# A change to a kernel

A Trainium2 kernel in raw Bass. Each change is traced through the code before it is run; then its result is given, and at the end why.

## The inputs

From the reference program:

~~~python
D_MODEL = 1024
BATCH = 1
SEQ = 512
DEPTH = 1
HG_HEADS = 8
HG_HEAD_DIM = 128
HG_WIDTH = HG_HEADS * HG_HEAD_DIM
HG_CHUNK = 64
LRU_WIDTH = D_MODEL
LRU_HEADS = 8
LRU_HEAD_DIM = LRU_WIDTH // LRU_HEADS
LRU_CONV = 4
LRU_C = 8.0
CONV_WIDTH = D_MODEL
CONV_KERNEL = 31
N_BRANCH = 3
D_FF = 2816
MIX_COLS = (4 * HG_WIDTH) + (2 * LRU_WIDTH) + (2 * CONV_WIDTH) + (N_BRANCH * D_MODEL)
_first_inputs = first_inputs
_narrow_inputs = first_inputs
GRID_W = 64
CTX_LEN = 256
A_HEADS = 8
A_HEAD_DIM = 64
D_A = A_HEADS * A_HEAD_DIM
LORA_W = 64
LORA_A = 64
LORA_G = 128
B_HEADS = 8
B_HEAD_DIM = 64
D_B = B_HEADS * B_HEAD_DIM
WIN_H = 8
WIN_W = 16
N_EXPERTS = 16
N_GROUPS = 4
EXPERTS_PER_GROUP = N_EXPERTS // N_GROUPS
TOP_K = 2
D_EXPERT = 512
RMS_EPS = 1e-6
GN_EPS = 64e-5
IN_SPLITS = (D_A, D_A, D_A, 2 * LORA_W, 2 * LORA_A, LORA_G, D_B, D_B, D_B, D_MODEL, D_MODEL)
IN_COLS = sum(IN_SPLITS)
IN_OFFSETS = tuple(int(o) for o in np.cumsum(IN_SPLITS)[:-1])
def setup_inputs(seed=0):
    out = dict(first_inputs(seed))
    for name, value in second_inputs(seed + 1).items():
        if name != "x":
            out[name + "_2"] = value
    return out
def setup_inputs(seed=0):
    import zlib
    import numpy as np
    out = dict(_drawn_inputs(seed))
    spreads = {}
    factors = {'cv_dw_b': 3.132,
     'cv_ln_g': 4.837,
     'cv_ln_b': 4.827,
     'ctx_2': 8.0,
     'c_ctx_2': 8.0,
     'mod_b_2': 8.0,
     'norm1_g_2': 8.0,
     'norm2_g_2': 37.686,
     'rw_w0_2': 43.512,
     'rw_w_lora_b_2': 64.0,
     'rw_a0_2': 64.0,
     'rw_a_lora_b_2': 64.0,
     'rw_k_k_2': 64.0,
     'rw_k_a_2': 64.0,
     'rw_r_k_2': 3.138,
     'rw_ln_g_2': 64.0,
     'rw_ln_b_2': 64.0,
     'na_q_g_2': 8.0,
     'na_k_g_2': 8.0,
     'na_rpb_2': 8.0,
     'proj_b_2': 7.306,
     'router_bias_2': 8.0}
    for name, (base, spread) in spreads.items():
        noise = np.random.default_rng([zlib.crc32(name.encode()), seed]).standard_normal(out[name].shape)
        drawn = base * np.exp(spread * noise) if base else spread * noise
        out[name] = jnp.asarray(drawn.astype(out[name].dtype))
    for name, factor in factors.items():
        out[name] = (out[name] * factor).astype(out[name].dtype)
    return out
~~~

## The kernel

This version passes the check below. Parts that the changes do not touch are left out, as marked.

~~~python
from contextlib import ExitStack
import numpy as np
import concourse.bass as bass
from concourse import mybir
ALU = mybir.AluOpType
ACT = mybir.ActivationFunctionType
AX = mybir.AxisListType
F32 = mybir.dt.float32
U32 = mybir.dt.uint32
F32R = mybir.dt.float32r
P = 128
T = 512
TC = 256
TA = T + TC
D = 1024
DT = D // P
FF = 2816
FT = FF // P
HEADS = 8
SLAB = 8
RING = 4
E = 16
DE = 512
NB = 23
SLOTS = NB * P
LEVELS = (64, 32, 16, 8, 4, 2, 1)
CONV = 31
PAR = [
    ("norm_ffn1", DT), ("norm_mix", DT), ("norm_ffn2", DT), ("norm_final", DT), ("norm1", DT), ("norm2", DT),
# ... lines 30 to 36 stand in the diff
for _n, _c in PAR:
    PAR_AT[_n] = _at
    _at += _c
# ... lines 40 to 46 stand in the diff
for _n, _c in PARTS:
    SLAB_AT[_n] = _at
    _at += _c
N_SLABS = _at
SPLIT_AT = {}
_at = 0
for _n, _c in PARTS:
    if _n in ("ffn1_in", "ffn1_out", "hv0", "hq0", "hv1", "hgrn", "lru", "ffn2_in", "ffn2_out", "merge", "mix_out", "in2", "v2", "gates", "proj", "out2"):
        SPLIT_AT[_n] = _at
        _at += _c
class Steps:
    def __init__(self, sem, names, base=0):
        self.sem, self.names, self.base = sem, names.split(), base
        assert len(set(self.names)) == len(self.names)
    def at(self, unit, name):
        return unit * len(self.names) + (self.base + self.names.index(name) + 1)
    def end(self, units):
        return self.base + units * len(self.names)
class Order:
    def __init__(self, sem, marks):
        self.sem = sem
        self.value = {mark: n + 1 for n, mark in enumerate(marks)}
        assert len(self.value) == len(marks)
    def at(self, name, unit):
# ... lines 71 to 77 stand in the diff
            return ctx.enter_context(nc.sbuf_tensor(name, shape, dt))
        def sem(name):
            return ctx.enter_context(nc.semaphore(name))
        place = {}
        def both_types(name, shape):
            at = (nc.sbuf_base + 31) // 32 * 32
            plain = sb(name, shape)
            place[name] = at
            return plain, nc.alloc_sbuf_tensor_at(name + "_r", shape, F32R, offset=at)
        ring, ring_r = both_types("ring", [P, RING, SLAB, P])
        resid, resid_r = both_types("resid", [P, DT, T])
        xn, xn_r = both_types("xn", [P, DT, T])
        pv = sb("pv", [P, NPAR])
        negpv = sb("negpv", [P, 1])
        ones = sb("ones", [P, P])
        ident = sb("ident", [P, P])
# ... lines 94 to 99 left out
        std = sb("std", [P, T])
        scr = sb("scr", [P, 32])
        mem_at = (nc.sbuf_base + 31) // 32 * 32
        mem = sb("mem", [P, 69 * T])
        def part_of_mem(name, first, shape, dt=F32R):
# ... lines 105 to 119 left out
        psum = ctx.enter_context(nc.psum_tensor("psum", [P, 8, T], F32))
        def col(name, i=0, n=1):
            a = PAR_AT[name]
            return pv[:, a + i:a + i + n] if isinstance(i, int) else pv[:, bass.ds(i + a, n)]
        slab_in = [sem(f"slab_in{r}") for r in range(RING)]
        slab_used = sem("slab_used")
        x_in = sem("x_in")
# ... lines 127 to 130 left out
        sq_ready = sem("sq_ready")
# ... lines 132 to 134 left out
        xn_ready = sem("xn_ready")
        resid_ready = sem("resid_ready")
# ... lines 137 to 145 left out
        hid_ready = sem("hid_ready")
# ... lines 147 to 151 left out
        def use_slab(pe, part, j, i=0, per=0):
            s, v = slab(part, j, i, per)
            pe.wait_ge(slab_in[s], v)
            return ring[:, s, :, :]
        def f(ap):
            return ap.bitcast(F32)
        def split_hi(act, part, j, i=0, per=0):
            w = use_slab(act, part, j, i, per)
            act.activation(WHI.get(part, whi)[:, (SLAB_AT[part] + j) % RING, :, :], w, ACT.Copy).then_inc(w_hi, 1)
# ... lines 161 to 173 left out
        def x_hi_act(act, norms, xh):
            for j in range(DT):
                act.wait_ge(xn_ready, DT * norms + j + 1)
                act.activation(xh[:, j, :], xn[:, j, :], ACT.Copy).then_inc(x_hi, 1)
        def x_lo_tile(dve, name, xh, j):
            dve.wait_ge(x_hi, INPUT_AT[name] + j + 1)
            dve.tensor_tensor(xn_r[:, j, :], xn[:, j, :], f(xh[:, j, :]), ALU.subtract).then_inc(x_lo, 1)
        def start_pool(pool):
            pool.memset(ones[:, :], 1.0).then_inc(const_ready, 1)
            pool.memset(ident[:, :], 0.0).then_inc(const_ready, 1)
# ... lines 184 to 210 left out
        def start_sync(sp):
            sp.dma_start(pv[:, :], par).then_inc(par_in, 16)
            sp.dma_start(resid[:, :, :], x_t).then_inc(x_in, 16)
        def stream_sync(sp):
            for r in range(RING):
                sp.dma_start(ring[:, r, :, :], stream[r]).then_inc(slab_in[r], 16)
            last = N_SLABS // RING * RING
            with sp.Fori(1, last // RING) as i:
                for r in range(RING):
                    sp.wait_ge(slab_used, i * RING + (r + 1 - RING))
                    sp.dma_start(ring[:, r, :, :], stream[i * RING + r]).then_inc(slab_in[r], 16)
            for g in range(last, N_SLABS):
                sp.wait_ge(slab_used, g + 1 - RING)
                sp.dma_start(ring[:, g % RING, :, :], stream[g]).then_inc(slab_in[g % RING], 16)
# ... lines 225 to 232 left out
        def start_dve(dve):
# ... lines 234 to 241 left out
            step(dve.reciprocal(lb[:, 1, :], lb[:, 0, :]).then_inc(v.sem, 1), "smx")
# ... lines 243 to 251 left out
            step(dve.reciprocal(scr[:, 24:32], scr[:, 0:8]).then_inc(v.sem, 1), "sp0")
# ... lines 253 to 259 left out
        def root(act, n):
            act.preload_act_table_set("natural_log_exp_and_others")
            act.wait_ge(sum_ready, n + 1)
            act.activation(std[:, :], psum[:, NORM_BANK[n], :], ACT.Ln, bias=eps[:, 0:1], scale=1.0 / D).then_inc(std_ready, 1)
            act.wait_ge(std_ready, n + 1)
            act.activation(std[:, :], std[:, :], ACT.Exp, scale=-0.5).then_inc(rstd_ready, 1)
        def norm_act(act, n, updates, ready=None, before=None):
            if not updates:
                act.wait_ge(x_in, 16)
                act.wait_ge(const_ready, N_CONST)
            for j in range(DT):
                if before is not None:
                    before(j)
                if updates:
                    act.wait_ge(ready or resid_ready, updates - DT + j + 1)
                act.activation(xn[:, j, :], resid[:, j, :], ACT.Square).then_inc(sq_ready, 1)
            root(act, n)
        def norm_sum(pe, n, j):
            pe.wait_ge(sq_ready, DT * n + j + 1)
            ins = pe.matmul(psum[:, NORM_BANK[n], :], ones[:, :], xn[:, j, :], start=j == 0, stop=j == DT - 1)
# ... lines 280 to 286 left out
        def norm_dve(dve, n, gain, target, xh=None, name=None):
            dve.wait_ge(rstd_ready, n + 1)
            for j in range(DT):
                dve.scalar_tensor_tensor(target[:, j, :], resid[:, j, :], col(gain, j), std[:, :],
                                         ALU.mult, ALU.mult).then_inc(xn_ready, 1)
                if xh is not None and j >= 2:
                    x_lo_tile(dve, name, xh, j - 2)
# ... lines 294 to 299 stand in the diff
            with pe.Fori(0, FT // 2) as i:
                for half in range(2):
                    pe.wait_ge(hid_ready, 2 * i + (base + half + 1))
                    for b in range(2):
                        w = use_split(pe, part, 2 * half + b, i, 4)
                        for k in range(DT):
                            if half == 0 and b == 0:
                                pe.wait_ge(x_lo, INPUT_AT[f"ffn{n + 1}"] + k + 1)
                            ins = product(pe, psum[:, 2 * half + b, :], w, k, ffn_xh[:, k, :], xn_r[:, k, :],
                                          k == 0, k == DT - 1)
                        ins.then_inc(slab_used, 1)
            part = f"ffn{n + 1}_out"
            def out_slab(k, j, i, per, start, stop):
# ... lines 313 to 315 left out
                ins.then_inc(slab_used, 1)
            pe.wait_ge(hid_ready, 2 + base + FT)
# ... lines 318 to 324 left out
            for m in range(DT):
                for k in (FT - 2, FT - 1):
                    w = use_split(pe, part, k)
                    ins = product(pe, psum[:, m, :], w, m, hid_hi[:, k, :], hid_lo[:, k, :], False, k == FT - 1)
                    if m == DT - 1:
                        ins.then_inc(slab_used, 1)
# ... lines 331 to 336 left out
        def ffn_act(act, n):
            base = n * FT
            part = f"ffn{n + 1}_in"
            split_hi(act, part, 0)
            split_hi(act, part, 1)
            x_hi_act(act, 2 * n, ffn_xh)
            with act.Fori(0, FT // 2) as i:
                for half in range(2):
                    split_hi(act, part, 2 * half + 2, i, 4)
                    split_hi(act, part, 2 * half + 3, i, 4)
                    act.wait_ge(slab_used, i * 4 + (SLAB_AT[part] + 2 * half + 2))
                    act.wait_ge(hid_ready, 2 * i + (base + half + 1))
# ... lines 349 to 357 stand in the diff
                for j in range(4):
                    split_lo(pool, part, j, i, 4)
            for j in range(3 * FT // 4 * 4, 3 * FT):
                split_lo(pool, part, j)
        def ffn_dve(dve, n):
            base = n * FT
            with dve.Fori(0, FT // 2) as i:
                for half in range(2):
                    dve.wait_ge(sig_ready, 2 * i + (base + half + 1))
                    dve.tensor_tensor(gu[:, half, :], gu[:, half, :], psum[:, 2 * half, :], ALU.mult).then_inc(sg_ready, 1)
                    dve.wait_ge(sg_ready, 2 * i + (base + half + 1))
                    dve.tensor_tensor(gu[:, half, :], gu[:, half, :], psum[:, 2 * half + 1, :], ALU.mult).then_inc(hraw_ready, 1)
# ... lines 370 to 375 stand in the diff
                else:
                    dve.wait_ge(slab_used, SLAB_AT[f"ffn{n + 1}_out"] + FT)
                dve.scalar_tensor_tensor(resid[:, m, :], psum[:, m, :], 0.5, resid[:, m, :],
                                         ALU.mult, ALU.add).then_inc(resid_ready, 1)
# ... lines 380 to 386 left out
        hval = mem[:, 8 * T:16 * T].rearrange("p (c d) -> p c d", c=4)
# ... lines 388 to 408 left out
        def hgrn_pool(pool):
            pool.dma_start(vb, vbias).then_inc(vb_in, 16)
            pool.memset(zero_row[:, :], 0.0).then_inc(zero_ready, 1)
            pool.wait_ge(zero_ready, 1)
            pool.dma_start(xs_dram.rearrange("(b p) d -> p b d", p=P),
                           zero_row[:, :].unsqueeze(1).to_broadcast([P, NB + 1, D])).then_inc(xs_zeroed, 16)
            pool.wait_ge(resid_ready, DT)
            for j in range(3):
                split_lo(pool, "hq0", j)
            pool.dma_start(spill, resid[:, :, :]).then_inc(mix_spilled, 16)
# ... lines 419 to 428 left out
        def hgrn_product(pe, bank, h, n):
# ... lines 430 to 434 left out
            ins.then_inc(slab_used, 1)
# ... lines 436 to 444 left out
        def hgrn_values(pe, g):
            for s in range(4):
# ... lines 447 to 458 left out
                ins.then_inc(slab_used, 1)
        def proj_done(eng, h, n):
            part, j = head_slab(h, n - 1)
            eng.wait_ge(slab_used, SLAB_AT[part] + j + 1)
# ... lines 463 to 523 left out
        def hgrn_act(act):
# ... lines 525 to 527 left out
            def query(h, count):
                proj_done(act, h, 1)
                act.wait_ge(hi.sem, hi.at(h - 1, "s7"))
                act.activation(hq, psum[:, 0, :], ACT.Sigmoid, bias=b(0, h)).then_inc(s, count)
            def gate(h, count):
                proj_done(act, h, 2)
                act.wait_ge(hv.sem, hv.at(h - 2, "y2"))
                act.activation(hgl[h % 2], psum[:, 1, :], ACT.Sigmoid, bias=b(3, h)).then_inc(s, count)
# ... lines 536 to 543 left out
            def head(h):
# ... lines 545 to 563 left out
                act.activation(hkdT, psum[:, 4, :], ACT.Copy).then_inc(s, 3 if last else 1)
# ... lines 565 to 576 left out
                act.activation(ho, psum[:, 4, :], ACT.Square).then_inc(s, 2 if last else 1)
# ... lines 578 to 829 left out
        def ln_root_act(act):
            s = ln_act.sem
            act.wait_ge(ln_pe.sem, ln_pe.at(0, "var"))
            act.activation(std[:, :], psum[:, 7, :], ACT.Ln, bias=eps[:, 1:2], scale=1.0 / D).then_inc(s, 1)
            act.wait_ge(s, ln_act.at(0, "lnv"))
            act.activation(std[:, :], std[:, :], ACT.Exp, scale=-0.5).then_inc(s, 1)
            for j in range(DT):
                act.wait_ge(ln_dve.sem, ln_dve.at(0, f"n{j}"))
                act.activation(lnsq[:, j, :], y_cv[:, j, :], ACT.Sigmoid, bias=col("cv_ln_b", j)).then_inc(s, 1)
        def lru_dve(dve):
# ... lines 840 to 844 left out
            def channels(j, last):
# ... lines 846 to 855 left out
                dve.wait_ge(la.sem, la.at(j, "sb"))
# ... lines 857 to 883 left out
                dve.wait_ge(la.sem, la.at(j, "mult"))
# ... lines 885 to 892 left out
        def late_taps(dve, first, n):
            for i in range(first, first + n):
                t, j = EARLY + i // DT, i % DT
                if i < DT:
                    dve.wait_ge(lv.sem, lv.end(DT))
# ... lines 898 to 901 left out
        def ln_centre_dve(dve):
            s = ln_dve.sem
            dve.wait_ge(ln_pe.sem, ln_pe.at(0, "mu"))
            dve.tensor_scalar(mu, psum[:, 6, :], 1.0 / D, None, ALU.mult).then_inc(s, 1)
# ... lines 906 to 923 left out
        def merge_pe(pe):
            for n in range(STEPS):
# ... lines 926 to 944 left out
                ins.then_inc(slab_used, 1)
# ... lines 946 to 950 left out
                ins.then_inc(slab_used, 1)
            for m in range(DT):
                pe.wait_ge(resid_ready, DT + m - 1)
# ... lines 954 to 958 left out
                ins.then_inc(slab_used, 1)
# ... lines 960 to 963 left out
        def merge_act(act):
# ... lines 965 to 969 left out
            def high(m):
                act.wait_ge(sum_dve, DT + m + 1)
                act.activation(mrg_hi[:, m, :], merged[:, m, :], ACT.Copy).then_inc(x_hi, 1)
            for n in range(STEPS):
                b, m = divmod(n, DT)
                act.wait_ge(slab_used, SLAB_AT["merge"] + 2 * n + 1)
                if n >= 2:
                    act.wait_ge(gated_dve, n - 1)
                act.activation(gt[:, n % 2, :], psum[:, 2 * (n % 3), :], ACT.Sigmoid,
                               bias=col("b_mix", (8 + b) * DT + m)).then_inc(gate_act, 1)
                next_slab(2 * n + 4)
                next_slab(2 * n + 5)
                if b == 0 and m >= 4:
                    if m == 4:
                        act.wait_ge(lv.sem, lv.end(DT))
                    for k in (2 * m - 8, 2 * m - 7):
                        act.activation(y_hi[1][:, k, :], y_lru[:, k, :], ACT.Copy).then_inc(y_hi_act, 1)
# ... lines 987 to 989 left out
                if n in (LN_STEP + 1, LN_STEP + 2):
                    for k in range(4 * (n - LN_STEP - 1), 4 * (n - LN_STEP)):
                        act.wait_ge(ln_dve.sem, ln_dve.at(0, f"y{k}"))
                        act.activation(y_hi[2][:, k, :], y_cv[:, k, :], ACT.Copy).then_inc(y_hi_act, 1)
# ... lines 994 to 996 left out
        def merge_dve(dve):
# ... lines 998 to 1003 left out
            for n in range(STEPS):
                b, m = divmod(n, DT)
                dve.wait_ge(slab_used, SLAB_AT["merge"] + 2 * n + 2)
# ... lines 1007 to 1031 left out
            for m in range(DT):
                dve.wait_ge(slab_used, SLAB_AT["mix_out"] + m + 1)
                dve.tensor_tensor(resid[:, m, :], psum[:, 6 + m % 2, :], resid[:, m, :], ALU.add).then_inc(resid_ready, 1)
        Z = mem[:, 0:23 * TA].rearrange("p (n t) -> p n t", t=TA)
        vB = mem[:, 17664:17664 + 6 * T].rearrange("p (n c) -> p n c", c=T)
        hc = mem[:, 20736:20736 + DT * TC].rearrange("p (k t) -> p k t", t=TC)
        N0 = 22784
        sqc = mem[:, N0:N0 + DT * TC].rearrange("p (k t) -> p k t", t=TC)
        stdc = mem[:, N0 + DT * TC:N0 + DT * TC + TC]
        yb = mem[:, N0:N0 + 4 * T].rearrange("p (k t) -> p k t", t=T)
# ... lines 1042 to 1055 stand in the diff
        cn_pe = sem("ctxnorm_pe")
        cn_dve = sem("ctxnorm_dve")
        in2_act = sem("in2_act")
        in2_dve = sem("in2_dve")
        v2_act = sem("v2_act")
        v2_dve = sem("v2_dve")
        spilled = sem("spilled")
# ... lines 1063 to 1118 stand in the diff
            def shifted(j):
                dve.wait_ge(mid, DT * (n - 4) + j + 1)
                dve.tensor_scalar(xn[:, j, :], xn[:, j, :], shift(j), None, ALU.add).then_inc(xn_ready, 1)
            def low(j):
                if n == 4:
                    dve.wait_ge(x_hi, INPUT_AT["in2"] + j + 1)
                    dve.tensor_tensor(xn_r[:, j, :], xn[:, j, :], f(xh2[:, j, :]), ALU.subtract).then_inc(x_lo, 1)
# ... lines 1126 to 1134 left out
        def rstd_dve(dve, n):
            dve.wait_ge(rstd_ready, n + 1)
        def block2_pool(pool):
            pool.wait_ge(resid_ready, 3 * DT)
            pool.dma_start(shared[:, 0:11 * P], masks).then_inc(mask_in, 16)
            pool.dma_start(hc, ctx_t).then_inc(ctx_in, 16)
            pool.wait_ge(xn_ready, 4 * DT)
            pool.dma_start(spill, resid[:, :, :]).then_inc(spilled, 16)
# ... lines 1143 to 1153 left out
        qk_act = Order(sem("qk_act"), [("sq", 0), ("sq", 1), ("root", 0), ("sq", 2), ("root", 1), ("sq", 3), ("root", 2),
# ... lines 1155 to 1158 left out
        def qk_sum(pe, n):
# ... lines 1160 to 1162 left out
            else:
                pe.wait_ge(qk_act.sem, qk_act.at("root", n - 1))
# ... lines 1165 to 1169 left out
        def qk_square(act, n):
# ... lines 1171 to 1179 left out
            act.activation(qk_scratch(n), src, ACT.Square).then_inc(qk_act.sem, 1)
# ... lines 1181 to 1188 left out
        def qk_norm(dve, n):
            rstd = qk_scratch(n)
            dve.wait_ge(qk_act.sem, qk_act.at("root", n))
            dve.reciprocal(rstd, rstd).then_inc(qk_dve.sem, 1)
            dve.wait_ge(qk_dve.sem, qk_dve.at("inv", n))
            z = Z[:, NORMED[n], 0:T] if n < 4 else Z[:, NORMED[n], :]
            dve.scalar_tensor_tensor(z, z, col("q_g") if n < 4 else col("k_g"), rstd, ALU.mult, ALU.mult).then_inc(qk_dve.sem, 1)
        def block2_pe(pe):
            for t in range(23):
# ... lines 1198 to 1212 left out
                ins.then_inc(slab_used, 1)
# ... lines 1214 to 1217 left out
            for s in range(4):
# ... lines 1219 to 1229 left out
                ins.then_inc(slab_used, 1)
# ... lines 1231 to 1234 left out
        def block2_act(act):
            split_hi(act, "in2", 0)
            split_hi(act, "in2", 1)
            for j in range(DT):
                act.wait_ge(xn_ready, 4 * DT + j + 1)
                act.activation(xh2[:, j, :], xn[:, j, :], ACT.Copy).then_inc(x_hi, 1)
            split_hi(act, "in2", 2)
            split_hi(act, "in2", 3)
            for j in range(DT):
                act.wait_ge(cn_dve, 2 + DT + j)
                act.activation(hch[:, j, :], hc[:, j, :], ACT.Copy).then_inc(x_hi, 1)
            for t in range(23):
                act.wait_ge(slab_used, SLAB_AT["in2"] + t + 1)
                act.activation(Z[:, IN2[t], 0:T], psum[:, t % 2, :], ACT.Copy).then_inc(in2_act, 1)
                if t + 4 < 23:
                    split_hi(act, "in2", t + 4)
                else:
                    split_hi(act, "v2", t + 4 - 23)
# ... lines 1253 to 1258 left out
            for n in range(3):
                split_hi(act, "gates", n)
            act.wait_ge(slab_used, SLAB_AT["v2"] + 4)
            for tt in range(3):
                act.activation(vB[:, tt, :], psum[:, tt, :], ACT.Copy).then_inc(v2_act, 1)
            na_act(act)
            rwkv_act(act)
# ... lines 1266 to 1283 stand in the diff
            for j in range(DT):
                dve.wait_ge(cn_dve, 2 + j)
                dve.tensor_scalar(hc[:, j, :], hc[:, j, :], modv[:, j, 1:2], None, ALU.add).then_inc(cn_dve, 1)
            for j in range(DT):
                dve.wait_ge(x_hi, INPUT_AT["ctx"] + j + 1)
                dve.tensor_tensor(hcl[:, j, :], hc[:, j, :], f(hch[:, j, :]), ALU.subtract).then_inc(x_lo, 1)
            for t in range(23):
                if IN2[t] in BOTH:
                    u = t - 4
                    dve.wait_ge(slab_used, SLAB_AT["in2"] + t + 1)
# ... lines 1294 to 1296 left out
            dve.wait_ge(slab_used, SLAB_AT["v2"] + 4)
# ... lines 1298 to 1326 left out
        def na_pool(pool):
            def biases(p):
# ... lines 1329 to 1333 left out
                for hh in range(2):
                    pool.dma_start(rb[p % 2][:, hh, :, :], rpb[2 * p + hh].rearrange("p (j c) -> p j c", j=16)).then_inc(rb_in, 16)
# ... lines 1336 to 1339 left out
            def store(n):
                pool.wait_ge(gate_tanh, n + 1)
                pool.dma_start(gates_dram[:, n, :], tanh_sb[n % 2]).then_inc(gate_stored[n % 2], 16)
# ... lines 1343 to 1356 left out
        def na_pe(pe):
            def scores(g):
                p, hh, qt = pair(g), head(g), rows(g)
                r = slice(64 * hh, 64 * hh + 64)
                if g == 0:
                    pe.wait_ge(qk_dve.sem, qk_dve.end())
# ... lines 1363 to 1380 left out
            def values(g):
# ... lines 1382 to 1385 left out
                first = pair(g) * P + 64 * head(g)
# ... lines 1387 to 1395 left out
            def gate(g, part):
                n, first = g // 2, 4 * (g % 2) + 2 * part
# ... lines 1398 to 1402 left out
                if first == DT - 2:
                    ins.then_inc(slab_used, 1)
# ... lines 1405 to 1416 left out
        def na_act(act):
            def probs(g):
                u = g % 8
                act.wait_ge(na_d.sem, na_d.at("n", g))
                act.activation(sc[:, g % 2, :], sc[:, g % 2, :], ACT.Exp, bias=stat[:, 1, u:u + 1],
                               accum_out=stat[:, 2, u:u + 1]).then_inc(na_a.sem, 1)
            def out(p):
                act.wait_ge(na_p.sem, na_p.at("y", p))
                act.activation(yb[:, p, :], psum[:, 4, :], ACT.Copy).then_inc(na_a.sem, 1)
            def gate(n):
                act.wait_ge(slab_used, SLAB_AT["gates"] + n + 1)
# ... lines 1428 to 1431 left out
            for g in range(UNITS):
                act.wait_ge(na_p.sem, na_p.at("t", g))
                act.activation(pT[:, g % 2, 0:T], psum[:, 4, :], ACT.Copy).then_inc(na_a.sem, 1)
# ... lines 1435 to 1443 left out
        def na_dve(dve):
# ... lines 1445 to 1467 left out
            for g in range(UNITS):
# ... lines 1469 to 1472 left out
                dve.reciprocal(stat[:, 3, u:u + 1], stat[:, 2, u:u + 1]).then_inc(s, 1)
# ... lines 1474 to 1479 left out
        L = 64
        W8 = 8 * L
        regions = {"a": [15 * TA, N0], "b": [N0 + 4 * T, 69 * T]}
        def take(n, where):
            lo, hi_ = regions[where]
            assert lo + n <= hi_, (where, n)
            regions[where][0] += n
            return mem[:, lo:lo + n]
# ... lines 1488 to 1521 left out
        class Marks:
# ... lines 1523 to 1528 left out
            def at(self, c, n):
                return self.value[c, n]
            def end(self):
# ... lines 1532 to 1692 left out
        def rwkv_pe(pe):
# ... lines 1694 to 1708 left out
            def tiles(n, bank, *terms, start=None, at=None):
                first = n * L if at is None else at
# ... lines 1711 to 1910 left out
        def rwkv_dve(dve):
# ... lines 1912 to 1946 left out
            def cumulate(c, d):
# ... lines 1948 to 1951 left out
                cs, sw = csb[:, 4 * L * d:4 * L * (d + 1)], sgb[d][:, 0:4 * L]
# ... lines 1953 to 1990 left out
            def level_x(c, l):
                for d in range(2):
                    wait(pe_l, c, f"W{l}{d}")
                    wait(dve_m, c, "X") if l == 1 else wait(dve_l, c, f"x{l - 1}{d}")
                    first = 4 * L if l == 5 else 0
# ... lines 1996 to 2152 left out
            dve.wait_ge(xa.sem, xa.at(0, "std"))
# ... lines 2154 to 2520 left out
        def moe_act(act):
# ... lines 2522 to 2533 left out
            def h_high(b):
                act.wait_ge(hT_done, b + 1)
                act.activation(hh[:, :, :], psum[:, 2, :].rearrange("p (k t) -> p k t", t=P), ACT.Copy).then_inc(hh_done, 1)
            def store(b, used):
# ... lines 2538 to 2540 left out
                for n in range(2):
                    act.activation(y_t[:, n * T:(n + 1) * T], psum[:, 5 + n, :], ACT.Copy).then_inc(y_out, 1)
                act.wait_ge(y_out, b * 2 + 2)
                act.dma_start(ys_dram[bass.ds(b * P, P), :], y_t[:, :]).then_inc(y_st, 16)
            x_high(0, 0)
            act.wait_ge(e_used, 4)
            act.activation(sig_t[:, :], psum[:, 0, :], ACT.Sigmoid).then_inc(sig_done, 1)
            x_high(1, 1)
            hi_part(act, 0, 1)
            def block(b, odd):
# ... lines 2551 to 2555 left out
                act.activation(sig_t[:, :], psum[:, 0, :], ACT.Sigmoid).then_inc(sig_done, 1)
# ... lines 2557 to 2570 left out
        def router_dve(dve):
# ... lines 2572 to 2596 left out
            dve.reciprocal(score, score).then_inc(s, 1)
# ... lines 2598 to 2613 left out
            dve.tensor_scalar(g4(pen), ing.unsqueeze(2).to_broadcast([P, 16, 4]), -1.0, 3.0e38, ALU.add, ALU.mult).then_inc(s, 1)
# ... lines 2615 to 2632 left out
            dve.reciprocal(inv, den).then_inc(s, 1)
            T_("gate", "inv", g16(gate), g16(gate), inv.unsqueeze(2).to_broadcast([P, 4, E]), ALU.mult)
            e128, cnt, over, cum, before, rel = r16[0:6]
# ... lines 2636 to 2654 left out
            dve.tensor_scalar(before, before, 128.0, 1920.0, ALU.mult, ALU.add).then_inc(s, 1)
# ... lines 2656 to 2679 left out
        def moe_dve(dve):
# ... lines 2681 to 2727 left out
            for m in range(DT):
                dve.wait_ge(back_pe, m + 1)
                dve.scalar_tensor_tensor(resid[:, m, :], psum[:, m, :], modv[:, 5 * DT + m, 0:1], resid[:, m, :],
# ... lines 2731 to 2740 left out
            ffn_pool(pool, 0)
            hgrn_pool(pool)
            lru_pool(pool)
            ffn_pool(pool, 1)
            block2_pool(pool)
# ... lines 2746 to 2752 stand in the diff
            hgrn_act(act)
            lru_act(act)
            merge_act(act)
            norm_act(act, 2, 16, before=lambda j: split_hi(act, "mix_out", j + 4) if j < 4 else None)
            ffn_act(act, 1)
# ... lines 2758 to 2766 left out
            ffn_pe(pe, 1)
            mod_and_norms_pe(pe)
            block2_pe(pe)
        @block.vector
# ... lines 2771 to 2778 stand in the diff
            hgrn_dve(dve)
            lru_dve(dve)
            merge_dve(dve)
            norm_dve(dve, 2, "norm_ffn2", xn, ffn_xh, "ffn2")
            ffn_dve(dve, 1)
            norm_dve(dve, 3, "norm_final", resid)
            block2_dve(dve)
def columns(v):
    v = np.asarray(v)
    return v.reshape(-1, P).T
def k_slabs(w):
    w = np.asarray(w)
    m = w.shape[1] // P
    return w.reshape(DT, P, m, P).transpose(2, 1, 0, 3)
def constants():
    a, b = np.arange(P)[:, None], np.arange(P)[None, :]
# ... lines 2795 to 2797 left out
    first = np.clip(q - 8, 0, 48)
# ... lines 2799 to 2804 left out
    return np.concatenate([m.astype(np.float32) for m in out], axis=1)
# ... lines 2806 to 2821 left out
    return np.concatenate([w, bias, order], axis=1)
def expert_slabs(i):
    first = np.stack([i["moe_w1_2"][0], i["moe_w3_2"][0]], axis=1).reshape(E, 2, 4, 2, P, DE)
    first = first.transpose(0, 1, 2, 4, 3, 5).reshape(E, 8, P, 2 * DE)
    second = i["moe_w2_2"][0].reshape(E, 4, P, D)
    return np.concatenate([first, second], axis=1).reshape(12 * E, P, D)
def lay_out(inputs):
    i = {k: np.asarray(v) for k, v in inputs.items()}
    parts = []
    def ffn(w_in, w_out):
        s = k_slabs(w_in)
        parts.append(s.reshape(2, FT, P, SLAB, P).transpose(1, 0, 2, 3, 4).reshape(2 * FT, P, SLAB, P))
        parts.append(w_out.reshape(FT, P, SLAB, P))
    ffn(i["ffn1_w_in"][0], i["ffn1_w_out"][0])
    mix = k_slabs(i["w_in_mix"][0]).reshape(11, DT, P, SLAB, P)
    heads = mix[[0, 3, 1]].transpose(1, 0, 2, 3, 4).reshape(-1, P, SLAB, P)
    values = i["w_in_mix"][0][:, 2048:3072].reshape(4, 2, P, 2, 4, P).transpose(3, 0, 2, 1, 4, 5).reshape(2, 4, P, SLAB, P)
    parts.extend([heads[0:3], values[0], values[1], heads[3:]])
    parts.append(mix[[4, 5, 6, 7]].transpose(1, 0, 2, 3, 4).reshape(-1, P, SLAB, P))
    branch = np.stack([k_slabs(i["w_branch"][0, b]) for b in range(3)])
# ... lines 2842 to 2848 stand in the diff
    gates = k_slabs(in2[:, 3456:5504]).reshape(2, DT, P, SLAB, P)
    proj = np.concatenate([i["proj_a_2"][0], i["proj_b_2"][0]])
    parts.append(gates.transpose(1, 0, 2, 3, 4).reshape(-1, P, SLAB, P))
    parts.append(k_slabs(proj))
    parts.append(k_slabs(i["w_out_2"][0]))
    stream = np.concatenate(parts)
    assert stream.shape[0] == N_SLABS, (stream.shape, N_SLABS)
    two = lambda v: np.concatenate([v, v])
    table = {
        "norm_ffn1": i["norm_ffn1"], "norm_mix": i["norm_mix"], "norm_ffn2": i["norm_ffn2"],
        "norm_final": i["norm_final"], "norm1": i["norm1_g_2"], "norm2": i["norm2_g_2"], "b_mix": i["b_in_mix"],
        "lb_logits": i["hgrn_lb_logits"], "hg_norm": i["hg_norm"], "lru_conv_w": i["lru_conv_w"],
        "lru_conv_b": i["lru_conv_b"], "gate_b": i["lru_gate_b"], "lambda": i["lru_lambda"], "cv_w": i["cv_dw_w"],
# ... lines 2862 to 2868 stand in the diff
        c = columns(table[name])
        assert c.shape == (P, n), name
        cols.append(c)
    return {
# ... lines 2873 to 2878 stand in the diff
        "ctx_t": i["ctx_2"][0].T.reshape(DT, P, TC).transpose(1, 0, 2),
        "rpb": bias_rows(i["na_rpb_2"][0]),
        "router_w": router_rows(i),
        "lora": lora_rows(i),
        "experts": expert_slabs(i),
    }
def kernel(**inputs):
    import concourse.bacc as bacc
    from concourse.bass_utils import run_bass_kernel_spmd
    arrays = {name: np.ascontiguousarray(a) for name, a in lay_out(inputs).items()}
    nc = bacc.Bacc("TRN2", target_bir_lowering=False, num_devices=1)
    args = {name: nc.dram_tensor(name, list(a.shape), F32, kind="ExternalInput").ap() for name, a in arrays.items()}
    args["spill"] = nc.dram_tensor("spill", [P, DT, T], F32).ap()
    args["gates_dram"] = nc.dram_tensor("gates_dram", [P, 2 * DT, T], F32).ap()
    args["xs_dram"] = nc.dram_tensor("xs_dram", [SLOTS + P, D], F32).ap()
    args["ys_dram"] = nc.dram_tensor("ys_dram", [SLOTS, D], F32).ap()
    args["out"] = nc.dram_tensor("out", [P, DT, T], F32, kind="ExternalOutput").ap()
# ... lines 2896 to 2899 left out
~~~

## The check

Each version is built for the chip and then run in the instruction-level simulator with its race detector on. The run must end, and the outputs must be finite and agree with the reference within bounds. A version can fail by a data race, a semaphore race, a deadlock, NaN or inf, wrong values, a read of memory that it has not written, or a refusal by the build. The simulator fills memory that was never written with NaN and refuses most reads of bytes that still belong to an earlier tile.

## Change 1, to the kernel above

~~~diff
--- before.py
+++ after.py
@@ -30,7 +30,7 @@
     ("b_mix", 88), ("lb_logits", DT), ("hg_norm", 1), ("lru_conv_w", 4 * DT), ("lru_conv_b", DT),
     ("gate_b", 2 * DT), ("lambda", DT), ("cv_w", CONV * DT), ("cv_b", DT), ("cv_ln_g", DT), ("cv_ln_b", DT),
     ("mod_b", 48), ("w0", 8), ("a0", 8), ("k_k", 4), ("k_a", 4), ("r_k", 4), ("ln_g", 4), ("ln_b", 4),
-    ("q_g", 1), ("k_g", 1), ("c", 2 * DT),
+    ("q_g", 1), ("k_g", 1),
 ]
 PAR_AT = {}
 _at = 0
@@ -40,7 +40,7 @@
 NPAR = _at
 PARTS = [("ffn1_in", 2 * FT), ("ffn1_out", FT), ("hq0", 3), ("hv0", 4), ("hv1", 4),
          ("hgrn", 3 * HEADS - 3), ("lru", 4 * DT), ("merge", 6 * DT),
-         ("mix_out", DT), ("ffn2_in", 2 * FT), ("ffn2_out", FT), ("mod", 48), ("in2", 23), ("v2", 4),
+         ("mix_out", DT), ("ffn2_in", 2 * FT), ("ffn2_out", FT), ("in2", 23), ("v2", 4),
          ("gates", 2 * DT), ("proj", DT), ("out2", DT)]
 SLAB_AT = {}
 _at = 0
@@ -71,7 +71,7 @@
         return self.value[name, unit]
     def end(self):
         return len(self.value)
-def hybrid_block_kernel(nc, stream, par, x_t, vbias, gate_w, masks, ctx_t, rpb, router_w, lora, experts, spill, gates_dram, xs_dram, ys_dram, out):
+def hybrid_block_kernel(nc, stream, par, x_t, mod_w, c_rows, vbias, gate_w, masks, ctx_t, rpb, router_w, lora, experts, spill, gates_dram, xs_dram, ys_dram, out):
     ctx = ExitStack()
     with ctx:
         def sb(name, shape, dt=F32):
@@ -294,6 +294,54 @@
             if xh is not None:
                 x_lo_tile(dve, name, xh, DT - 2)
                 x_lo_tile(dve, name, xh, DT - 1)
+        MOD_SPLIT = (0, 20, 48)
+        MOD_BOTH = 2 * DT
+        mraw = sb("mraw", [P, 48, 2])
+        mod_wb = [mem[:, (44 + 2 * b) * T:(46 + 2 * b) * T] for b in range(4)]
+        mod_c = mem[:, 54 * T:58 * T].rearrange("p (s k) -> p s k", s=2)
+        mod_t = [mem[:, 58 * T:60 * T], mem[:, 52 * T:54 * T]]
+        mod_in = [sem(f"mod_w_in{b}") for b in range(4)]
+        mod_mul = sem("mod_silu_and_products")
+        mod_sum = sem("mod_sigmoid_and_sums")
+        def MOD_AT(m, s):
+            return (2 * m + s if m < MOD_BOTH else MOD_BOTH + m) + (2 if m < MOD_SPLIT[1] else 4)
+        def mod_vectors(m):
+            return range(2) if m < MOD_BOTH else range(1)
+        def mod_load(act, m, n):
+            if m - 4 >= MOD_SPLIT[n]:
+                act.wait_ge(mod_mul, MOD_AT(m - 3, 0))
+            act.dma_start(mod_wb[m % 4], mod_w[m]).then_inc(mod_in[m % 4], 16)
+        def mod_act(act, n):
+            first, end = MOD_SPLIT[n], MOD_SPLIT[n + 1]
+            act.dma_start(mod_c, c_rows).then_inc(x_in, 16)
+            for m in range(first, first + 4):
+                mod_load(act, m, n)
+            act.wait_ge(x_in, 16 * (n + 2))
+            act.wait_ge(hid_ready, 2 + (n + 1) * FT)
+            for s in range(2):
+                act.activation(mod_t[s], mod_c[:, s, :], ACT.Sigmoid).then_inc(mod_sum, 1)
+            for m in range(first, end):
+                g = m - first
+                for s in mod_vectors(m):
+                    t = mod_t[MOD_AT(m, s) % 2]
+                    act.wait_ge(mod_mul, MOD_AT(m, s) + 1)
+                    act.activation(t, t, ACT.Copy, accum_out=mraw[:, m, s:s + 1]).then_inc(mod_sum, 1)
+                if m + 4 < end:
+                    mod_load(act, m + 4, n)
+                if g < FT - 2:
+                    split_hi(act, f"ffn{n + 1}_out", 2 + g)
+        def mod_products_dve(dve, n):
+            before = MOD_AT(MOD_SPLIT[n], 0)
+            for s in range(2):
+                dve.wait_ge(mod_sum, before - 1 + s)
+                dve.tensor_tensor(mod_c[:, s, :], mod_c[:, s, :], mod_t[s], ALU.mult).then_inc(mod_mul, 1)
+            dve.wait_ge(mod_mul, before)
+            for m in range(MOD_SPLIT[n], MOD_SPLIT[n + 1]):
+                dve.wait_ge(mod_in[m % 4], 16 * (m // 4 + 1))
+                for s in mod_vectors(m):
+                    at = MOD_AT(m, s)
+                    dve.wait_ge(mod_sum, at - 1)
+                    dve.tensor_tensor(mod_t[at % 2], mod_wb[m % 4], mod_c[:, s, :], ALU.mult).then_inc(mod_mul, 1)
         def ffn_pe(pe, n):
             part = f"ffn{n + 1}_in"
             base = n * FT
@@ -349,9 +397,7 @@
                     act.activation(gu[:, half, :], psum[:, 2 * half, :], ACT.Sigmoid).then_inc(sig_ready, 1)
                     act.wait_ge(hraw_ready, 2 * i + (base + half + 1))
                     act.activation(hid_hi[:, 2 * i + half, :], gu[:, half, :], ACT.Copy).then_inc(hhi_ready, 1)
-            with act.Fori(0, 5) as i:
-                for j in range(4):
-                    split_hi(act, f"ffn{n + 1}_out", 2 + j, i, 4)
+            mod_act(act, n)
         def ffn_pool(pool, n):
             part = f"ffn{n + 1}_in"
             with pool.Fori(0, 3 * FT // 4) as i:
@@ -370,6 +416,7 @@
                     dve.wait_ge(hhi_ready, 2 * i + (base + half + 1))
                     dve.tensor_tensor(hid_lo[:, 2 * i + half, :], gu[:, half, :], f(hid_hi[:, 2 * i + half, :]),
                                       ALU.subtract).then_inc(hid_ready, 1)
+            mod_products_dve(dve, n)
             for m in range(DT):
                 if m < DT - 1:
                     dve.wait_ge(ffo_ready, (DT - 1) * n + m + 1)
@@ -1042,14 +1089,11 @@
         same_head = shared[:, 0:P]
         two_ident = shared[:, P:P + 64]
         window = shared[:, P + 64:2 * P]
-        cs = sb("cs", [P, 2 * DT])
         modv = sb("modv", [P, 48, 2])
         gm1 = sb("gm1", [P, DT, 2])
         gm2 = sb("gm2", [P, DT])
         mask_in = sem("mask_in")
         ctx_in = sem("ctx_in")
-        cs_act = sem("cs_act")
-        cs_dve = sem("cs_dve")
         mod_dve = sem("mod_dve")
         mid = sem("norm_mid")
         cn_act = Steps(sem("ctxnorm_act"), " ".join(f"q{j}" for j in range(DT)) + " std")
@@ -1063,56 +1107,23 @@
         xh2 = part_of_mem("xh2", 49 * T, [DT, T])
         hch = part_of_mem("hch", 44 * T + T // 2, [DT, TC])
         hcl = part_of_mem("hcl", 20736, [DT, TC])
-        modrow = mem[0:2, 0:48 * P]
-        row_pe = sem("mod_row_pe")
-        row_act = sem("mod_row_act")
-        turned = sem("mod_turned")
-        def mod_rows(pe, groups):
-            for n in groups:
-                if n >= 2:
-                    pe.wait_ge(row_act, n - 1)
-                for j in range(4):
-                    w = use_slab(pe, "mod", 4 * n + j).rearrange("p a c -> p (a c)")
-                    for kk in range(2):
-                        k = 2 * j + kk
-                        ins = pe.matmul(psum[0:2, 2 + n % 2, :], cs[:, k:k + DT + 1:DT], w[:, kk * T:(kk + 1) * T],
-                                        start=k == 0, stop=k == DT - 1)
-                    ins.then_inc(slab_used, 1)
-        def mod_turn(pe, groups):
-            for n in groups:
-                pe.wait_ge(row_act, n + 1)
-                for m in range(4 * n, 4 * n + 4):
-                    ins = pe.transpose(psum[:, 6, 2 * m:2 * m + 2], modrow[:, m * P:(m + 1) * P], ident[0:2, 0:2])
-            return ins
         def mod_and_norms_pe(pe):
-            pe.wait_ge(resid_ready, 2 * DT + 4)
-            pe.wait_ge(cs_dve, 1)
-            mod_rows(pe, range(0, 7))
             norm_pe(pe, 4)
             for j in range(DT):
                 pe.wait_ge(cn_act.sem, cn_act.at(0, f"q{j}"))
                 ins = pe.matmul(psum[:, 5, 0:TC], ones[:, :], sqc[:, j, :], start=j == 0, stop=j == DT - 1)
             ins.then_inc(cn_pe, 1)
-            mod_rows(pe, range(7, 12))
-            mod_turn(pe, range(12)).then_inc(turned, 1)
         def mod_and_norms_act(act):
-            def take(groups):
-                for n in groups:
-                    act.wait_ge(slab_used, SLAB_AT["mod"] + 4 * n + 4)
-                    act.activation(modrow[:, n * T:(n + 1) * T], psum[0:2, 2 + n % 2, :], ACT.Copy).then_inc(row_act, 1)
             norm_act(act, 3, 3 * DT)
-            take((0, 1, 2, 3))
+            for j in range(DT):
+                act.wait_ge(xn_ready, 3 * DT + j + 1)
+                act.activation(xn[:, j, :], resid[:, j, :], ACT.Square).then_inc(sq_ready, 1)
+            root(act, 4)
             act.wait_ge(ctx_in, 16)
             for j in range(DT):
                 act.activation(sqc[:, j, :], hc[:, j, :], ACT.Square).then_inc(cn_act.sem, 1)
-            for j in range(DT):
-                act.wait_ge(xn_ready, 3 * DT + j + 1)
-                act.activation(xn[:, j, :], resid[:, j, :], ACT.Square).then_inc(sq_ready, 1)
-            take((4, 5, 6))
-            root(act, 4)
             act.wait_ge(cn_pe, 1)
             act.activation(stdc, psum[:, 5, 0:TC], ACT.Sqrt, bias=eps[:, 0:1], scale=1.0 / D).then_inc(cn_act.sem, 1)
-            take(range(7, 12))
         def mod_norm_dve(dve, n, gain, shift):
             def scaled(j):
                 dve.scalar_tensor_tensor(xn[:, j, :], resid[:, j, :], gain(j), std[:, :], ALU.mult, ALU.mult).then_inc(mid, 1)
@@ -1266,18 +1277,20 @@
             merge2_act(act)
             moe_act(act)
         def block2_dve(dve):
-            rstd_dve(dve, 4)
-            dve.wait_ge(cn_act.sem, cn_act.at(0, "std"))
-            dve.reciprocal(stdc, stdc).then_inc(cn_dve, 1)
-            dve.wait_ge(turned, 1)
-            dve.tensor_tensor(modv[:, :, :], psum[:, 6, 0:96].rearrange("p (m s) -> p m s", s=2),
-                              col("mod_b", 0, 48).unsqueeze(2).to_broadcast([P, 48, 2]), ALU.add).then_inc(mod_dve, 1)
-            dve.wait_ge(mod_dve, 1)
+            dve.wait_ge(mod_sum, MOD_AT(48, 0))
+            dve.tensor_tensor(modv[:, 0:MOD_BOTH, :], mraw[:, 0:MOD_BOTH, :],
+                              col("mod_b", 0, MOD_BOTH).unsqueeze(2).to_broadcast([P, MOD_BOTH, 2]), ALU.add).then_inc(mod_dve, 1)
+            dve.tensor_tensor(modv[:, MOD_BOTH:48, 0:1], mraw[:, MOD_BOTH:48, 0:1],
+                              col("mod_b", MOD_BOTH, 48 - MOD_BOTH).unsqueeze(2), ALU.add).then_inc(mod_dve, 1)
+            dve.wait_ge(mod_dve, 2)
             dve.scalar_tensor_tensor(gm1[:, :, :], modv[:, DT:2 * DT, :], 1.0,
                                      col("norm1", 0, DT).unsqueeze(2).to_broadcast([P, DT, 2]), ALU.add, ALU.mult).then_inc(mod_dve, 1)
             dve.scalar_tensor_tensor(gm2[:, :], modv[:, 4 * DT:5 * DT, 0], 1.0, col("norm2", 0, DT), ALU.add, ALU.mult).then_inc(mod_dve, 1)
-            dve.wait_ge(mod_dve, 3)
+            dve.wait_ge(mod_dve, 4)
+            rstd_dve(dve, 4)
             mod_norm_dve(dve, 4, lambda j: gm1[:, j, 0:1], lambda j: modv[:, j, 0:1])
+            dve.wait_ge(cn_act.sem, cn_act.at(0, "std"))
+            dve.reciprocal(stdc, stdc).then_inc(cn_dve, 1)
             dve.wait_ge(cn_dve, 1)
             for j in range(DT):
                 dve.scalar_tensor_tensor(hc[:, j, :], hc[:, j, :], gm1[:, j, 1:2], stdc, ALU.mult, ALU.mult).then_inc(cn_dve, 1)
@@ -2746,7 +2759,6 @@
         @block.scalar
         def _(act):
             start_act(act)
-            act.activation(cs[:, :], col("c", 0, 2 * DT), ACT.Sigmoid).then_inc(cs_act, 1)
             norm_act(act, 0, 0)
             ffn_act(act, 0)
             norm_act(act, 1, 8)
@@ -2771,8 +2783,6 @@
         def _(dve):
             dve.sem_inc(hid_ready, 2)
             start_dve(dve)
-            dve.wait_ge(cs_act, 1)
-            dve.tensor_tensor(cs[:, :], cs[:, :], col("c", 0, 2 * DT), ALU.mult).then_inc(cs_dve, 1)
             norm_dve(dve, 0, "norm_ffn1", xn, ffn_xh, "ffn1")
             ffn_dve(dve, 0)
             norm_dve(dve, 1, "norm_mix", xn, xh1, "mix")
@@ -2842,7 +2852,6 @@
     parts.append(np.stack([mix[8:11], branch], axis=2).reshape(-1, P, SLAB, P))
     parts.append(k_slabs(i["w_out_mix"][0]))
     ffn(i["ffn2_w_in"][0], i["ffn2_w_out"][0])
-    parts.append(i["mod_w_2"][0].reshape(4, 2, P, 12, T).transpose(3, 0, 2, 1, 4).reshape(48, P, SLAB, P))
     in2 = i["w_in_2"][0]
     parts.append(k_slabs(in2[:, 0:2944])[[15, 16, 17, 18, 19, 20, 21, 22, *range(4, 14), 0, 1, 2, 3, 14]])
     parts.append(in2[:, 2944:3456].reshape(4, 2, P, 4, P).transpose(0, 2, 1, 3, 4).reshape(4, P, SLAB, P))
@@ -2862,7 +2871,6 @@
         "cv_b": i["cv_dw_b"], "cv_ln_g": i["cv_ln_g"], "cv_ln_b": i["cv_ln_b"], "mod_b": i["mod_b_2"],
         "w0": i["rw_w0_2"], "a0": i["rw_a0_2"], "k_k": i["rw_k_k_2"], "k_a": i["rw_k_a_2"], "r_k": i["rw_r_k_2"],
         "ln_g": i["rw_ln_g_2"], "ln_b": i["rw_ln_b_2"], "q_g": two(i["na_q_g_2"][0]), "k_g": two(i["na_k_g_2"][0]),
-        "c": np.stack([i["c_2"][0], i["c_ctx_2"]]),
     }
     cols = []
     for name, n in PAR:
@@ -2873,6 +2881,8 @@
         "stream": stream,
         "par": np.concatenate(cols, axis=1),
         "x_t": i["x"][0].T.reshape(DT, P, T).transpose(1, 0, 2),
+        "mod_w": i["mod_w_2"][0].reshape(D, 48, P).transpose(1, 2, 0),
+        "c_rows": np.broadcast_to(np.stack([i["c_2"][0].reshape(D), i["c_ctx_2"].reshape(D)]), (P, 2, D)),
         "vbias": np.broadcast_to(i["b_in_mix"][0, 2048:3072], (P, D)),
         "gate_w": i["lru_gate_w"][0].transpose(2, 1, 0, 3),
         "masks": constants(),
~~~

### Trace

1. Hunks in order.
- PAR drops "c" (16 columns); PARTS drops "mod" (48 slabs). The signature gains `mod_w`, `c_rows`.
- New block: `mraw` [P,48,2]; `mod_wb` at mem 44T..52T; `mod_t[1]` 52T..54T; `mod_c` 54T..58T; `mod_t[0]` 58T..60T; six semaphores; `mod_act`, `mod_products_dve`.
- `ffn_act`: the loop of 20 `split_hi` becomes `mod_act`. `ffn_dve`: products go before the resid updates.
- Removed: `cs`, `modrow`, five semaphores, the PE row/turn matmuls (banks 2, 3, 6). Norm 4 squares move ahead of the ctx squares on ScalarE.
- `block2_dve`: `modv` from `mraw` in two instructions, `mod_dve` waits 2 and 4, `stdc` reciprocal moved after `mod_norm_dve`.
- Host: stream loses mod, gains `mod_w`, `c_rows`.

2. Counts. `MOD_AT`: m=0 gives 2,3; m=15 gives 32,33; m=16 gives 34; m=19 gives 37; m=20 gives 40; m=47 gives 67; `MOD_AT(48, 0)`=68. Run 0 does 2 silu products and 32+4 products: `mod_mul` ends at 38. Run 1 does 2+28: 68. `mod_sum` has the same totals. The final `dve.wait_ge(mod_sum, MOD_AT(48, 0))` is met exactly by the last sum.

3. First trips, n=0. ScalarE writes `mod_t[0]`, `mod_t[1]` (`mod_sum` 1, 2). VectorE waits 1, then 2 (`before - 1 + s`), and raises `mod_mul` to 1, 2. `dve.wait_ge(mod_mul, 2)` makes both silu halves visible. Product at=2 waits `mod_sum`≥1, writes `mod_t[0]`, `mod_mul`=3; ScalarE waits at+1=3 and sums, `mod_sum`=3. Product at=4 rewrites `mod_t[0]` after `mod_sum`≥3, exactly that sum. Middle, at=34 (m=16): waits 33, meaning sum 32 is done. Run 1: before=40, waits 39, 40; counts after run 0 are 38, so the sigmoids supply 39 and 40. Last, at=67: wait 66 covers sum 65, the former user of `mod_t[1]`. No overwrite is early.

4. Weight buffers. m=4 waits `mod_mul`≥MOD_AT(1,0)=4, both products of m=0. m=19 waits MOD_AT(16,0)=34, the products of m=15. m=20..23 carry no wait; their buffers' run-0 readers ended before ScalarE passed `mod_mul`≥38. m=24 waits MOD_AT(21,0)=41, product 20. `mod_in[0]` for m=20: loads 0,4,8,12,16,20 make 96 = 16*(5+1). Each load is issued after VectorE consumed its predecessor, so no completion increments mix.

5. `x_in`. Could `act.wait_ge(x_in, 16)` in norm 0 be met by the new DMA? That DMA is issued by ScalarE after that wait. Then 32 and 48 are full totals with all contributors counted. VectorE sees `mod_c` through `mod_sum`, raised after that wait.

6. What do the buffers overwrite? The lines placing `ffn_xh`, `gu`, `whi` in mem are left out. If `ffn_xh` is under `mod_wb`: in its loop ScalarE last waits `slab_used` at SLAB_AT+44, all input products, and these waited on `x_lo`, so every reader of `ffn_xh` is done. If `gu` is under `mod_t`: the sigmoids wait `hid_ready`≥2+(n+1)*FT, the last lo subtraction. The rest of 54T..60T cannot be checked.

7. Splits and deadlock. `if g < FT - 2` gives slabs 2..21, 20 splits, in both runs (20 and 28 trips), matching the removed 5*4. Each needs `slab_in`, which needs PE to release four slabs earlier; PE needs only splits and `hid_ready`. VectorE's products need ScalarE's sums, never PE output. ScalarE waits on nothing from the resid loop inside `mod_act`. No cycle.

8. Pool running ahead. In run 0 the last split follows the last sum, so Pool's final `split_lo` comes after all mod work and `hgrn_pool` cannot touch the buffers early. In run 1, eight trips follow the last split, but `block2_pool` waits `resid_ready`≥3*DT, after VectorE's products. `hc` is 40.5T..44.5T and meets `mod_wb[0]`; its last use is m=44 (at=64), and product 67 was preceded by `mod_sum`≥66, hence complete. Where `shared` lies is not printed.

9. Later ScalarE/VectorE writes: `sqc` 44.5T..48.5T, `xh2` 49T..57T, `hch` from 44.5T. All are written by ScalarE after its last `mod_mul` wait, so product reads are finished.

10. Removed PE waits: `resid_ready` 2*DT+4, `cs_dve`, `row_act`. The first two protected banks 2, 3 and `cs`, now unused there. `norm_pe(4)` starts on `sq_ready`, raised after `xn_ready` 3*DT+j+1, which follows root 3 and all `resid` updates, so its bank has no live reader. Bank 5 comes after the ctx squares, later still.

11. Norm order. `root(act, 4)` overwrites `std` after squares waited `xn_ready` up to 4*DT, so norm 3's reads of `std` are done. PE does norm 4, then ctx; ScalarE issues in the same order. `stdc` needs `cn_pe`, not VectorE. `low(j)` waits `x_hi`, which ScalarE raises after `stdc` and the splits; no dependence on the moved reciprocal. The reciprocal is still `cn_dve` 1, and `hc` updates start at 2 after the `std` wait, so ctx squares have read `hc`.

12. `rstd_dve(dve, 4)` now sits before `mod_norm_dve`, before the first xn write. `mod_dve`: two `modv` writes reach 2, gm1/gm2 reach 4. `modv[:, 16:48, 1]` is never written; printed readers use column 1 only at m<8 and gm1's 8..15, others use column 0.

13. Ring slots: 48 is divisible by 4, so "in2" keeps its slot residue; "mod" was not in the SPLIT_AT list, so split counts stand. The stream loses exactly 48 slabs.

14. Values. `reshape(D, 48, P).transpose(1, 2, 0)` makes `mod_w[m]` [P,1024], row p holding output m*128+p over d; `c_rows` is [P,2,D]. The free-axis sum equals the former row product plus transpose. The Trainium skill on ScalarE activation tables says the accumulator output adds fp32 results along the free dim; the existing Exp path uses `accum_out` over reused slots, so each starts afresh.

15. Legality and space. All operands are SBUF fp32 at partition 0; VectorE pairs share a quadrant. DMAs from ScalarE are plain copies. `mraw` adds 384 B, `cs` and pv give back 128 B: net +256 B. The full total cannot be formed. Semaphores rise by one.

16. Weighing: all counts close, and no printed line leaves an access unordered. The riskiest new access is the unguarded load into 44T..52T, closed by `act.wait_ge(slab_used, ...)` in the ffn loop. Residual doubt lies in unprinted placements (`shared`, `whi`). The forecast is that the version passes.

Verdict before the run: it passes the check (chance of passing: 80 in 100).

### Result

The version passed the check. It also gave the right result on a Trainium2 chip.

## Why change 1 passed

A near version read memory that it had not written, or went out of bounds:

~~~text
RuntimeError: Attempt to read data for sbuf tensor mraw (id: 32) accessed memory that's partially uninitialized
~~~

From that version to this one:

~~~diff
--- before.py
+++ after.py
@@ -1279,11 +1279,13 @@
         def block2_dve(dve):
             dve.wait_ge(mod_sum, MOD_AT(48, 0))
-            dve.tensor_tensor(modv[:, :, :], mraw[:, :, :],
-                              col("mod_b", 0, 48).unsqueeze(2).to_broadcast([P, 48, 2]), ALU.add).then_inc(mod_dve, 1)
-            dve.wait_ge(mod_dve, 1)
+            dve.tensor_tensor(modv[:, 0:MOD_BOTH, :], mraw[:, 0:MOD_BOTH, :],
+                              col("mod_b", 0, MOD_BOTH).unsqueeze(2).to_broadcast([P, MOD_BOTH, 2]), ALU.add).then_inc(mod_dve, 1)
+            dve.tensor_tensor(modv[:, MOD_BOTH:48, 0:1], mraw[:, MOD_BOTH:48, 0:1],
+                              col("mod_b", MOD_BOTH, 48 - MOD_BOTH).unsqueeze(2), ALU.add).then_inc(mod_dve, 1)
+            dve.wait_ge(mod_dve, 2)
             dve.scalar_tensor_tensor(gm1[:, :, :], modv[:, DT:2 * DT, :], 1.0,
                                      col("norm1", 0, DT).unsqueeze(2).to_broadcast([P, DT, 2]), ALU.add, ALU.mult).then_inc(mod_dve, 1)
             dve.scalar_tensor_tensor(gm2[:, :], modv[:, 4 * DT:5 * DT, 0], 1.0, col("norm2", 0, DT), ALU.add, ALU.mult).then_inc(mod_dve, 1)
-            dve.wait_ge(mod_dve, 3)
+            dve.wait_ge(mod_dve, 4)
             rstd_dve(dve, 4)
             mod_norm_dve(dve, 4, lambda j: gm1[:, j, 0:1], lambda j: modv[:, j, 0:1])
~~~

The place that could most easily break is the read of `mraw`. `mod_vectors(m)` gives `range(2)` for m below `MOD_BOTH` (16) and `range(1)` from there on. `mod_act` therefore writes both columns of rows 0 to 15 but only column 0 of rows 16 to 47. The 32 elements per partition of column 1 in rows 16 to 47 have no writer.

The near version added `mraw[:, :, :]` to the bias in one instruction and stopped with "accessed memory that's partially uninitialized" on `mraw`. The passing version reads `mraw[:, 0:MOD_BOTH, :]` and `mraw[:, MOD_BOTH:48, 0:1]`, which are exactly the written elements. The matching part of `modv` stays unwritten, and the printed readers avoid it: `gm1` takes rows 8 to 15, `gm2` takes column 0, the shifts take rows 0 to 7, and the last resid update takes column 0.

Two instructions instead of one now write `modv`, and each raises `mod_dve`, so the waits became 2 and 4. `dve.wait_ge(mod_sum, MOD_AT(48, 0))` waits for 68, the total of 4 sigmoids and 64 sums, so every written element has landed.

The deciding rule, that a read must not include bytes never written, comes from the check and its message.

The trace in hindsight. The forecast was right. Step 2 fixed the totals (38 after the first run, 68 after the second), and steps 3 and 4 closed the reuse of `mod_t` and the weight buffers. 

Step 12 came nearest to the neighbouring fault: it noted that `modv[:, 16:48, 1]` is never written and checked its readers. It did not ask the same of `mraw`, where the near version failed, and it did not name the narrowed slices.

Steps 6, 8 and 10 rested partly on left-out placements (`ffn_xh`, `gu`, `shared`, `NORM_BANK`). The pass settles those doubts for the simulator. The correct run on the chip shows right values there, though not that every order is guarded.

To carry over. When a change computes only some columns of a buffer for some rows, compare the set of elements written with every slice that reads it, and recount the semaphore waits when one instruction is split in two.
